# A change to a kernel

A Trainium2 kernel in Tile. Each change is traced through the code before it is run; then its result is given, and at the end why.

## The inputs

From the reference program:

~~~python
D_MODEL = 1024
BATCH = 1
SEQ = 512
DEPTH = 2
MLSTM_HEADS = 4
MLSTM_DH = 64
MLSTM_CHUNK = 64
CONV_K = 4
HGRN_HEADS = 4
HGRN_DK = 64
HGRN_DV = 64
HGRN_CHUNK = 32
SWA_Q_HEADS = 8
SWA_KV_HEADS = 2
SWA_DH = 64
WINDOW = 128
ROPE_THETA = 500000.0
ROT_DIM = SWA_DH // 4
D_FF = 4 * D_MODEL
PLE_DIM = 256
EPS = 1e-6
MLSTM_W = MLSTM_HEADS * MLSTM_DH
HGRN_KW = HGRN_HEADS * HGRN_DK
HGRN_VW = HGRN_HEADS * HGRN_DV
SWA_QW = SWA_Q_HEADS * SWA_DH
SWA_KVW = SWA_KV_HEADS * SWA_DH
MIX_W = MLSTM_W + HGRN_VW + SWA_QW
IN_SPLITS = (MLSTM_W, MLSTM_W, MLSTM_W, MLSTM_W, MLSTM_HEADS, MLSTM_HEADS,
             HGRN_KW, HGRN_KW, HGRN_VW, HGRN_VW, SWA_QW, SWA_KVW, SWA_KVW)
IN_W = 4 * MLSTM_W + 2 * MLSTM_HEADS + 2 * HGRN_KW + 2 * HGRN_VW + SWA_QW + 2 * SWA_KVW
HEAD_DIM = 64
MIX_WIDTH = D_MODEL
A_HEADS = 4
DIFF_QK_DIM = HEAD_DIM // 2
DIFF_V_DIM = HEAD_DIM
B_HEADS = 6
C_HEADS = 6
DILATED_PATTERNS = ((128, 1), (512, 4), (2048, 16))
Q_BLOCK = 128
D_FF_2 = 2816
def setup_inputs(seed=0):
    out = dict(first_inputs(seed))
    for name, value in second_inputs(seed + 1).items():
        if name != "x":
            out[name + "_2"] = value
    return out
def setup_inputs(seed=0):
    import zlib
    import numpy as np
    out = dict(_drawn_inputs(seed))
    spreads = {}
    factors = {'mlstm_conv_b': 6.907,
     'mlstm_norm_g': 3.499,
     'hgrn_lb_logits': 8.0,
     'hgrn_norm_g': 3.157,
     'swa_q_norm_g': 8.0,
     'swa_k_norm_g': 8.0,
     'swa_sinks': 5.84,
     'ple_norm_g': 7.245,
     'ple_post_norm_g': 2.716,
     'b_mod_2': 4.057,
     'g_attn_2': 8.0,
     'diff_lambda_2': 8.0,
     'subln_g_2': 36.64,
     'forget_bias_2': 30.765,
     'g_mlp_2': 8.0,
     'conv_b_2': 8.0,
     'g_final_2': 8.308}
    for name, (base, spread) in spreads.items():
        noise = np.random.default_rng([zlib.crc32(name.encode()), seed]).standard_normal(out[name].shape)
        drawn = base * np.exp(spread * noise) if base else spread * noise
        out[name] = jnp.asarray(drawn.astype(out[name].dtype))
    for name, factor in factors.items():
        out[name] = (out[name] * factor).astype(out[name].dtype)
    return out
~~~

## The kernel

This version passes the check below. Parts that the changes do not touch are left out, as marked.

~~~python
import math
from contextlib import ExitStack, contextmanager
import numpy as np
import concourse.bass as bass
import concourse.tile as tile
from concourse import mybir
F32 = mybir.dt.float32
F32R = mybir.dt.float32r
BF16 = mybir.dt.bfloat16
I32 = mybir.dt.int32
AF = mybir.ActivationFunctionType
ALU = mybir.AluOpType
# ... lines 13 to 15 left out
P = 128
S = 512
NT = S // P
D = 1024
NF = D // P
DEPTH = 2
EPS = 1e-6
SUB_EPS = 1e-5
BIG = -1.0e30
HSLOT = 1056
FULL = (slice(0, S),)
HALVES = (slice(0, S // 2), slice(S // 2, S))
# ... lines 28 to 35 left out
NF2 = DFF2 // P
CH2 = (6, 6, 5, 5)
def _rows(ap, shape):
    return ap.broadcast_to(shape)
class Builder:
    def __init__(self, ctx, tc, d, out, cfg=None):
        self.tc, self.nc, self.d, self.out = tc, tc.nc, d, out
        self.cfg = cfg or {}
        nc = self.nc
        pool = lambda n, **k: ctx.enter_context(tc.tile_pool(name=n, bufs=1, **k))
        self.cp, self.gp, self.wp = pool("cp"), pool("gp"), pool("wp")
        self.pp, self.dp = pool("pp", space=PSUM), pool("dp", space=DRAM)
        cp = self.cp
        self.sets = ("A", "B")
        self.nmm, self.banks = 0, ("mm",)
        self.x = []
        for i in range(NF):
            t = cp.tile([P, S], F32, name=f"x{i}")
            nc.sync.dma_start(t, d["xT"][:, i * S:(i + 1) * S])
            self.x.append(t)
        self.ident = cp.tile([P, P], F32, name="ident")
        nc.gpsimd.dma_start(self.ident, d["c_ident"])
# ... lines 58 to 63 stand in the diff
        return self.gp.tile([P, S], dt, name="slot" + which, tag=which, bufs=16)
    @contextmanager
    def wide(self):
        self.banks = ("mm", "S", "T")
        yield
        self.banks = ("mm",)
    def mm(self):
        self.nmm += 1
        return self.ps(self.banks[self.nmm % len(self.banks)])
    def tmp(self, pool):
        return pool.tile([P, S], F32, name="tmp", tag="tmp", bufs=4)
    def ps(self, tag, shape=(P, S), name=None):
        bufs = {'mm': 3, 'S': 2, 'T': 2, 'o': 1}[tag]
        return self.pp.tile(list(shape), F32, name=name or "ps_" + tag, tag="ps_" + tag, bufs=bufs)
    def rsqrt(self, pool, out, src, scale, eps, n, name, part=P):
        nc = self.nc
        v = pool.tile([P, n], F32, name=name + "_v", tag="rs_v%d" % n, bufs=2)[:part]
        t = pool.tile([P, n], F32, name=name + "_t", tag="rs_t%d" % n, bufs=2)[:part]
        nc.vector.tensor_scalar(v, src, scale, eps, ALU.mult, ALU.add)
        oi = out.bitcast(I32)
        nc.vector.tensor_scalar(oi, v.bitcast(I32), 1, None, ALU.arith_shift_right)
        nc.vector.tensor_scalar(oi, oi, -1, 0x5F3759DF, ALU.mult, ALU.add)
        for _ in range(3):
            nc.vector.tensor_tensor(t, out, out, ALU.mult)
            nc.vector.scalar_tensor_tensor(t, t, -0.5, v, ALU.mult, ALU.mult)
            nc.vector.scalar_tensor_tensor(out, t, 1.5, out, ALU.add, ALU.mult)
    def split(self, hi, lo, src, eng=None):
# ... lines 91 to 108 stand in the diff
        for i, (ah, al, bh, bl) in enumerate(prs):
            nc.tensor.matmul(out, ah, bh, start=i == 0, stop=False)
            nc.tensor.matmul(out, ah, bl, start=False, stop=False)
            nc.tensor.matmul(out, al, bh, start=False, stop=i == n - 1)
# ... lines 113 to 164 stand in the diff
        if bc:
# ... lines 166 to 182 stand in the diff
        nc = self.nc
        pos = pool.tile([P, NT], I32, name="pos")
        nc.gpsimd.dma_start(pos, self.d["posT"])
# ... lines 186 to 216 left out
        r3 = r.rearrange("p (t f) -> p t f", f=8)
        c3_ = rc.rearrange("p (t f) -> p t f", f=8)
        nc.scalar.activation(self.cc[:, :, 0:8], c3_, AF.Sin)
# ... lines 220 to 242 stand in the diff
            nc.gpsimd.dma_start(t, self.d["row1"][l, off:off + n].partition_broadcast(P))
            return t
        def tok_sink(off, n, dst):
            b = bias(off, n)
            return lambda t, pt: nc.vector.scalar_tensor_tensor(dst(t), pt, rt[:, t:t + 1], b, ALU.mult, ALU.add)
        yf = {}
        def feat_sink(base):
            def sink(m, pt, sl):
                j = base + m
                if j < 4:
                    t = self.slot(Y)
                    y = t
                else:
                    t = mp.tile([P, S + 4], F32, name=f"yf{j}")
                    y = t[:, 4:S + 4]
                nc.vector.tensor_tensor(y, pt, R, ALU.mult)
                nc.scalar.activation(y, y, AF.Identity, bias=fv[:, j:j + 1])
                yf[j] = t
            return sink
        def feat(g):
            self.feat_group(self.wload("w_f1", l * 4 + g, 8 * 256), 8, 2, act, feat_sink(2 * g))
        ysw = [mp.tile([P, 768], F32, name=f"ysw{t}") for t in range(NT)]
        for g in range(3):
            w = self.wload("w_t1", l * 3 + g, 8 * 256)
# ... lines 267 to 294 left out
        sp = ctx.enter_context(self.pool(f"ml{l}"))
        ml = self.mlstm(l, mp, sp, yf, yv, yg, fv, fb)
        next(ml)
        for _ in range(9):
            next(hg)
        for _ in range(4):
            next(ml)
        gh = row[:, 0:512]
        nc.vector.tensor_scalar(gh, gh, 0.5, None, ALU.mult)
        for name, off, dst, silu in (("w_hg1", O_HG, gg, True), ("w_mo1", O_MO, gm, False)):
            w = self.wload(name, l, 8 * 256)
            b = bias(off, 256)
            def gate_sink(t, pt, b=b, dst=dst, silu=silu):
                z = dst[t]
                nc.vector.scalar_tensor_tensor(z, pt, rt[:, t:t + 1], b, ALU.mult, ALU.add)
                th = self.tmp(mp)[:, 0:256]
                nc.scalar.activation(th, z, AF.Tanh, scale=0.5)
                if silu:
                    nc.vector.scalar_tensor_tensor(th, th, 1.0, z, ALU.add, ALU.mult)
                    nc.vector.tensor_tensor(z, th, gh[:, 256:512], ALU.mult)
                else:
                    nc.vector.scalar_tensor_tensor(z, th, 1.0, gh[:, 0:256], ALU.add, ALU.mult)
            self.tok_group(w, 8, 256, act, gate_sink)
        sub = lambda y, i: [y[t][:, i * P:i * P + P] for t in range(NT)]
        sink = lambda m, pt, sl: nc.vector.tensor_tensor(self.x[m][:, sl], self.x[m][:, sl], pt, ALU.add)
        act = [self.to_feat(X, sub(ysw, i), "S") for i in range(4)]
        for g in range(2):
            self.feat_group(self.wload("w_oa1", l * 2 + g, 4 * 512), 4, 4, act, sink, 4 * g)
        for _ in hg:
            pass
        self.hgrn_out(gg)
        act = [self.to_feat(X, sub(gg, i)) for i in range(2)]
        self.feat_group(self.wload("w_oh1", l, 2 * 1024), 2, 8, act, sink)
# ... lines 328 to 334 stand in the diff
        for t in range(NT):
            nc.tensor.transpose(pt[:, t * P:t * P + P], src[t], self.ident)
        h, lo = self.slot(which, F32R), self.slot(which, F32R)
        self.split(h, lo, pt)
        return h, lo
    def swa(self, l, mp, sp, ysw, row):
# ... lines 341 to 347 left out
        for t in range(NT):
            for a, b in ((0, 8), (8, 10)):
                sq = self.tmp(mp)[:, 0:(b - a) * 64]
                nc.scalar.activation(sq, ysw[t][:, a * 64:b * 64], AF.Square)
                nc.vector.tensor_reduce(ssq[:, t * 10 + a:t * 10 + b], sq.rearrange("p (h e) -> p h e", e=64),
                                        AX.X, ALU.add)
        rr = sp.tile([P, NT * 10], F32, name="sw_r")
        self.rsqrt(sp, rr, ssq, 1.0 / 64, EPS, NT * 10, "sw")
# ... lines 356 to 380 left out
        for t in range(NT):
            k0 = max(0, t - 1) * P
            w = (t + 1) * P - k0
            tt = slice(t * P, t * P + P)
# ... lines 385 to 392 left out
                pt = self.ps("S")[:, :w]
# ... lines 394 to 419 left out
    def hgrn(self, l, mp, yf, yhi):
        nc = self.nc
        X, Y = self.sets
        sp = mp
# ... lines 424 to 439 left out
        tmp = lambda: self.tmp(mp)
# ... lines 441 to 443 left out
        for i in range(2):
# ... lines 445 to 463 left out
            th = tmp()
# ... lines 465 to 468 left out
            ee = sp.tile([P, NT], F32, name=f"hg_ee{i}")
# ... lines 470 to 481 left out
            kt = sp.tile([P, 3 * P], F32, name=f"hg_kt{i}")
            nc.scalar.copy(kt, pt[:, 0:3 * P])
            q_.append(q); k_.append(k); G_.append(G); qG.append(qg); kt_.append(kt); eE.append(ee)
        st = [[None] + [sp.tile([P, P], F32, name=f"hg_st{i}{c}") for c in range(3)] for i in range(2)]
# ... lines 486 to 499 left out
        A = [self.slot(Y) for h in range(4)]
# ... lines 501 to 506 left out
        for lev in range(8):
            h = 64 >> lev
            ops = []
            for i in range(2):
                if lev < 7:
# ... lines 512 to 515 left out
                    if h > 1:
                        mid = g4[:, :, 0, h - 1:h].broadcast_to([P, ns, h])
# ... lines 518 to 532 left out
                pt = self.ps("S")
# ... lines 534 to 573 left out
        for u in range(2):
            sq = tmp()
# ... lines 576 to 587 left out
    def mlstm(self, l, mp, sp, yf, yv, yg, fv, fb):
        nc = self.nc
        X, Y = self.sets
        pi, pf = self.ps("T"), self.ps("T")
        for t in range(NT):
            tt = slice(t * P, t * P + P)
# ... lines 594 to 599 left out
        B, nm = f, e
# ... lines 601 to 604 left out
        nc.scalar.activation(e, e, AF.Ln, bias=one)
# ... lines 606 to 611 left out
        md = self.dp.tile([1, 4 * S], F32, name=f"ml_md{l}")
        nc.gpsimd.dma_start(md.rearrange("o (h s) -> (o h) s", h=4), M)
        pc = self.ps("T")
        for t in range(NT):
            tt = slice(t * P, t * P + P)
# ... lines 617 to 622 left out
        cw, cb = fv[:, 8:24], fv[:, 24:28]
# ... lines 624 to 629 left out
        qk = {}
        for i in (0, 2, 1, 3):
# ... lines 632 to 638 left out
            th = sp.tile([P, S], F32, name="ml_W", tag="ml_W", bufs=2)
# ... lines 640 to 647 left out
        for h in range(4):
# ... lines 649 to 656 left out
            for j in range(NT):
                w = S - j * P
                js = slice(j * P, j * P + P)
# ... lines 660 to 664 left out
                if j < NT - 1:
                    nc.scalar.activation(W[:, P:w], Mb[:, j * P + P:S], AF.Exp, bias=aj, scale=-1.0)
                Pj = sp.tile([P, w], F32, name=f"ml_P{j}", tag=f"ml_P{j}", bufs=1)
                nc.vector.tensor_tensor(Pj, pt, W, ALU.mult)
                Ps.append(Pj)
            po = self.ps("T")
# ... lines 671 to 674 left out
            nc.scalar.copy(nS[:, :, h, :], po[:, 0:264].rearrange("p (t e) -> p t e", e=66))
            yield
    def mlstm_out(self, mp, sp, gm):
# ... lines 678 to 685 left out
        for u in range(2):
            sq = self.tmp(mp).rearrange("p (a e) -> p a e", e=64)
            nc.scalar.activation(sq, num[:, u * 8:u * 8 + 8, 0:64], AF.Square)
            nc.vector.tensor_reduce(ssq[:, u * 8:u * 8 + 8], sq, AX.X, ALU.add)
# ... lines 690 to 692 left out
        self.rsqrt(sp, rs, ssq, 1.0 / 64, EPS, 16, "ml")
        nc.vector.tensor_tensor(rs, rs, r, ALU.mult)
        for t in range(NT):
            for h in range(4):
# ... lines 697 to 710 stand in the diff
            def sink(m, pt, sl):
# ... lines 712 to 719 stand in the diff
                self.feat_group(self.wload("w_up1", l * 16 + c * 2 + g, 8 * 256), 8, 2, act, sink)
            acts[c] = out
# ... lines 722 to 738 stand in the diff
            self.mod_part(l, fp, (c - 1) * 6, c * 6)
            down(c - 1)
        pe = []
# ... lines 742 to 771 stand in the diff
        th = pool.tile([P, D], F32, name="sc_th", tag="wm", bufs=2)
        nc.scalar.activation(th, self.sc, AF.Tanh, scale=0.5)
        nc.vector.scalar_tensor_tensor(self.sc, th, 1.0, self.sc, ALU.add, ALU.mult)
        nc.vector.tensor_scalar(self.sc, self.sc, 0.5, None, ALU.mult)
    def mod_part(self, l, pool, j0, j1):
        nc = self.nc
        for j in range(j0, j1):
            w = pool.tile([P, D], F32, name="wm", tag="wm", bufs=2)
            nc.sync.dma_start(w, self.d["w_mod"][l][:, j * D:j * D + D])
            nc.vector.tensor_tensor_reduce(w, w, self.sc, 1.0, 0.0, ALU.mult, ALU.add, accum_out=self.mod[l][:, j:j + 1])
    def block2_consts(self, pool):
        nc = self.nc
        lv = lambda n, w: self.load_vec(pool, n, None, [P, w], n)
        self.c_caus = lv("c_caus", S)
        self.c_dil = lv("c_dil", S)
        self.ra = lv("c_ropea", NT * 64)
        self.rb = lv("c_ropeb", NT * 128)
        self.identb = pool.tile([P, P], BF16, name="identb")
# ... lines 790 to 822 stand in the diff
        a = mp.tile([P, 256], F32, name="rp_a", tag="rp_a", bufs=6)[:, :w]
        b = mp.tile([P, 256], F32, name="rp_b", tag="rp_b", bufs=2)[:, :w]
        hv = lambda ap: ap.rearrange("p (h e) -> p h e", e=2 * half)
        base = t * 4 * half
        bc = lambda lo, hi: tab[:, base + lo:base + hi].unsqueeze(1).broadcast_to([P, nh, hi - lo])
        p3, a3, b3 = hv(pt), hv(a), hv(b)
        nc.vector.tensor_tensor(a3, p3, bc(0, 2 * half), ALU.mult)
        nc.vector.tensor_tensor(b3[:, :, 0:half], p3[:, :, half:], bc(2 * half, 3 * half), ALU.mult)
        nc.vector.tensor_tensor(b3[:, :, half:], p3[:, :, 0:half], bc(3 * half, 4 * half), ALU.mult)
        nc.gpsimd.tensor_tensor(a, a, b, ALU.add)
        return a
    def rope_proj(self, mp, w, act, tab, half, dst):
        nc = self.nc
        a = {}
        def sink(t, pt):
            a[t] = self.rope_group(mp, pt, t, tab, half, 128 // half)
        self.tok_group(w, 8, 256, act, sink)
        for f in range(2):
            tp = self.ps("mm")
            for t in range(NT):
                nc.tensor.transpose(tp[:, t * P:t * P + P], a[t][:, f * P:f * P + P], self.ident)
            nc.scalar.copy(dst[f], tp)
    def softmax_block(self, mp, q, k, t, in1, scale, tri=False, row=None):
        nc = self.nc
        w = (t + 1) * P
        pt = self.ps("S")[:, :w]
        nc.tensor.matmul(pt, q[:, t * P:w], k[:, 0:w], start=True, stop=not tri,
                         tile_position=None if row is None else (row, 0))
# ... lines 851 to 853 left out
        st = mp.tile([P, 2], F32, name="at_st", tag="at_st", bufs=8)
        nc.vector.tensor_tensor_reduce(s, pt, in1, 1.0, -3.0e38, ALU.add, ALU.max, accum_out=st[:, 0:1])
        nc.vector.tensor_scalar(st[:, 0:1], st[:, 0:1], -scale, None, ALU.mult)
        nc.scalar.activation(s, s, AF.Exp, bias=st[:, 0:1], scale=scale, accum_out=st[:, 1:2])
        return s, st[:, 1:2]
    def pv(self, mp, s, t, po, v):
        nc = self.nc
        w = (t + 1) * P
        tp = self.ps("T")
        for c in range(t + 1):
            nc.tensor.transpose(tp[:, c * P:c * P + P], s[:, c * P:c * P + P], self.ident)
        pT = mp.tile([P, S], F32, name="at_pT", tag="at_pT", bufs=3)[:, :w]
# ... lines 866 to 884 stand in the diff
            self.tok_group(w, 8, cn, act, lambda t, pt: nc.scalar.copy(yc[t][:, c0:c0 + cn], pt))
        pf = self.ps("o")
        for t in range(NT):
            nc.tensor.transpose(pf[0:6, t * P:t * P + P], yc[t][:, 384:390], self.ident)
# ... lines 889 to 895 left out
        nc.scalar.activation(e, e, AF.Ln, bias=one)
        nc.vector.scalar_tensor_tensor(f, f, 0.0, e, ALU.min, ALU.subtract)
        nc.vector.tensor_tensor_scan(f, self.ones[0:6, 0:1].broadcast_to([6, S]), f, 0.0, ALU.mult, ALU.add)
# ... lines 899 to 901 left out
        for t in reversed(range(NT)):
            po = self.ps("o")
            den = mp.tile([P, 6], F32, name="at_den", tag="at_den", bufs=2)
            for h in range(6):
# ... lines 906 to 909 left out
                s, dn = self.softmax_block(mp, qk[h // 2][b:b + 64], qk[3 + h // 2][b:b + 64], t, fbt[:, :w], 0.125, True)
# ... lines 911 to 953 left out
        def attend(t):
            po = self.ps("o")
            den = mp.tile([P, 4], F32, name="df_den", tag="df_den", bufs=2)
            for h in range(4):
                m0 = 2 * h
                b0, b1 = (m0 % 4) * 32, (m0 % 4) * 32 + 32
                qt, kt = qka[m0 // 4], qka[2 + m0 // 4]
# ... lines 961 to 971 left out
            sq = self.tmp(mp)[:, 0:256].rearrange("p (h e) -> p h e", e=64)
            nc.scalar.activation(sq, o3, AF.Square)
            ssq = mp.tile([P, 4], F32, name="df_ssq", tag="df_ssq", bufs=2)
            nc.vector.tensor_reduce(ssq, sq, AX.X, ALU.add)
            r = mp.tile([P, 4], F32, name="df_r", tag="df_r", bufs=2)
            self.rsqrt(mp, r, ssq, 1.0 / 64, SUB_EPS, 4, "df")
# ... lines 978 to 980 left out
        yo = [self.slot(X)[:, 0:256] for t in range(NT)]
        wo = None
        def sink(m, pt, sl):
            nc.vector.scalar_tensor_tensor(self.x[m][:, sl], pt, mod[:, 16 + m:17 + m], self.x[m][:, sl],
                                           ALU.mult, ALU.add)
        for sl in HALVES:
            ts = range(sl.start // P, sl.stop // P)
            for t in ts:
                attend(t)
            if wo is None:
                for g in range(4):
                    self.feat_group(self.wload("w_oa2", l * 4 + g, 6 * 256), 6, 2, act, sink, 2 * g)
                wo = self.wload("w_ob2", l, 2 * 1024)
                aa = [(self.slot(Y, F32R), self.slot(Y, F32R)) for _ in range(2)]
            for i in range(2):
                pt = self.ps("T")[:, 0:S // 2]
                for u, t in enumerate(ts):
# ... lines 998 to 1059 stand in the diff
def build(tc, d, out, cfg=None):
# ... lines 1061 to 1086 stand in the diff
    for c in widths:
        g = w[:, o:o + c].reshape(K // P, P, c).transpose(1, 0, 2)
        if kind == "f":
            g = g.reshape(P, K // P, c // P, P).transpose(0, 2, 1, 3)
        out.append(g.reshape(P, -1))
# ... lines 1092 to 1096 left out
def pack(inp):
    a = {k: np.asarray(v) for k, v in inp.items()}
    f = {}
    f["xT"] = a["x"][0].T.reshape(NF, P, S).transpose(1, 0, 2).reshape(P, -1)
    f["pT"] = a["p"][:, 0].transpose(0, 2, 1).reshape(DEPTH, 2, P, S).transpose(0, 2, 1, 3).reshape(DEPTH, P, -1)
    f["posT"] = a["positions"][0].reshape(NT, P).T
    f["vec1"] = np.stack([np.concatenate([_feat(a[n][l]) for n in
                                          ("in_norm_g", "mlp_norm_g", "ple_norm_g", "ple_post_norm_g")], 1)
                          for l in range(DEPTH)])
    off = np.cumsum([0, 256, 256, 256, 256, 4, 4, 256, 256, 256, 256, 512, 128, 128])
    cols = {n: np.arange(off[i], off[i + 1]) for i, n in
            enumerate(("mq", "mk", "mv", "mo", "mi", "mf", "hq", "hf", "hi", "hg", "sq", "sk", "sv"))}
    perm = np.concatenate([np.arange(h * 64, h * 64 + 64) for h in SWA_ORDER])
    cols["sq"] = cols["sq"][perm]
    tok = np.concatenate([cols[n] for n in ("sq", "sk", "sv", "mv", "mi", "mf", "hi", "mo", "hg")])
    feat = np.concatenate([cols[n] for n in ("hf", "hq", "mq", "mk")])
    w_t, w_mv, w_hi, w_mo, w_hg, w_f, w_oa, w_oh, w_ob, w_up, w_dn, w_pp, w_pg = ([] for _ in range(13))
    row, rowg, fe = [], [], []
    for l in range(DEPTH):
# ... lines 1116 to 1130 left out
        cw = a["mlstm_conv_w"][l].reshape(4, 4, P).transpose(2, 1, 0).reshape(P, 16)
# ... lines 1132 to 1145 left out
    n2 = {n: [] for n in ("w_c2", "w_va2", "w_vb2", "w_b2", "w_bv2", "w_a2", "w_av2", "w_oa2", "w_ob2", "w_up2", "w_dn2_6",
                          "w_dn2_5", "row2", "conv2")}
    for l in range(DEPTH):
# ... lines 1149 to 1157 left out
        wo = a["w_out_2"][l]
# ... lines 1159 to 1209 left out
~~~

## The check

Each version is built for the chip and then run in the instruction-level simulator with its race detector on. The run must end, and the outputs must be finite and agree with the reference within bounds. A version can fail by a data race, a semaphore race, a deadlock, NaN or inf, wrong values, a read of memory that it has not written, or a refusal by the build. The simulator fills memory that was never written with NaN and refuses most reads of bytes that still belong to an earlier tile. Tile gives a tile its slot at its first write; tiles of one tag take their slots in the order in which the code first writes them, while other ready work may be reordered; a deadlock over slots is found when the kernel is built. The race detector takes semaphore waits and drains, with what follows from them, as order. Queue order serves between TensorE's matmuls and transposes, except in the row-tile case below; on another engine it does not order a compute instruction's write after an earlier compute instruction's read, whatever the distance. It also counts as data races, when nothing orders them, two engines on one PSUM bank and 32-partition quadrant, reads included; two matmuls from different row tiles of one tiling mode into one bank and quadrant; and two Pool instructions in which different Q7 cores both read or both write the same 16 partitions, the cores being counted from each operand's start partition. A wait on an engine's compute instruction covers its earlier compute instructions. Most reads of SBUF or PSUM bytes last written under another tensor's name are refused, padding included.

## Change 1, to the kernel above

~~~diff
--- before.py
+++ after.py
@@ -58,6 +58,8 @@
         self.ones = cp.tile([P, P], F32, name="ones")
         nc.vector.memset(self.ones, 1.0)
         self.mod = [cp.tile([P, 48], F32, name=f"mod{l}") for l in range(DEPTH)]
+        self.v1 = [self.load_vec(cp, "vec1", l, [P, 32], f"vec1_{l}", eng=nc.scalar) for l in range(DEPTH)]
+        self.v2 = [self.load_vec(cp, "vec2", l, [P, 64], f"vec2_{l}") for l in range(DEPTH)]
     def pool(self, name):
         return self.tc.tile_pool(name=name, bufs=1, reuse_waits="tile")
     def slot(self, which, dt=F32):
@@ -91,18 +93,31 @@
         nc = self.nc
         nc.scalar.copy(hi, src)
         nc.vector.tensor_tensor(lo, src, hi.bitcast(F32), ALU.subtract)
-    def wload(self, name, idx, n):
+    def wload(self, name, idx, n, pool=None):
         nc, wp = self.nc, self.wp
-        hs = []
+        hs, step = [], n // 2
         with self.tc.high_priority():
             for j in range(2):
-                raw = wp.tile([P, HSLOT], F32, name="wr", tag="wr", bufs=3)[:, :n // 2]
-                nc.sync.dma_start(raw, self.d[name][idx][:, j * n // 2:(j + 1) * n // 2])
-                hi = wp.tile([P, HSLOT], F32R, name="wh", tag="wh", bufs=4)[:, :n // 2]
-                lo = wp.tile([P, HSLOT], F32R, name="wl", tag="wl", bufs=4)[:, :n // 2]
-                self.split(hi, lo, raw)
-                hs.append((hi, lo))
-        return hs
+                raw = wp.tile([P, HSLOT], F32, name="wr", tag="wr", bufs=3)[:, :step]
+                nc.sync.dma_start(raw, self.d[name][idx][:, j * step:(j + 1) * step])
+                if pool is None:
+                    hi = wp.tile([P, HSLOT], F32R, name="wh", tag="wh", bufs=4)[:, :step]
+                    lo = wp.tile([P, HSLOT], F32R, name="wl", tag="wl", bufs=4)[:, :step]
+                    self.split(hi, lo, raw)
+                    hs.append((hi, lo))
+                    continue
+                for o in range(0, step, S):
+                    c = min(S, step - o)
+                    hi, lo = self.mtile(pool)
+                    self.split(hi[:, :c], lo[:, :c], raw[:, o:o + c])
+                    hs.append((hi, lo))
+        if pool is None:
+            return lambda o, c: tuple(t[:, o % step:o % step + c] for t in hs[o // step])
+        per = -(-step // S)
+        return lambda o, c: tuple(t[:, o % step % S:o % step % S + c] for t in hs[o // step * per + o % step // S])
+    def mtile(self, pool):
+        return (pool.tile([P, S], F32R, name="m_h", tag="m_h", bufs=self.nm),
+                pool.tile([P, S], F32R, name="m_l", tag="m_l", bufs=self.nm))
     def mm3(self, out, prs):
         nc = self.nc
         n = len(prs)
@@ -113,52 +128,47 @@
     def feat_group(self, w, kt, ng, act, sink, m0=0, parts=FULL):
         for sl in parts:
             for m in range(ng):
-                wh, wl = w[m // (ng // 2)]
-                o = (m % (ng // 2)) * kt * P
                 pt = self.mm()[:, :sl.stop - sl.start]
-                self.mm3(pt, [(wh[:, o + k * P:o + k * P + P], wl[:, o + k * P:o + k * P + P],
-                               act[k][0][:, sl], act[k][1][:, sl]) for k in range(kt)])
+                self.mm3(pt, [w((m * kt + k) * P, P) + (act[k][0][:, sl], act[k][1][:, sl]) for k in range(kt)])
                 sink(m0 + m, pt, sl)
     def tok_group(self, w, kt, c, act, sink):
         for t in range(NT):
             pt = self.mm()[:, :c]
             tt = slice(t * P, t * P + P)
-            prs = []
-            for k in range(kt):
-                wh, wl = w[k // (kt // 2)]
-                o = (k % (kt // 2)) * c
-                prs.append((act[k][0][:, tt], act[k][1][:, tt], wh[:, o:o + c], wl[:, o:o + c]))
-            self.mm3(pt, prs)
+            self.mm3(pt, [(act[k][0][:, tt], act[k][1][:, tt]) + w(k * c, c) for k in range(kt)])
             sink(t, pt)
-    def norm_stats(self, pool, xs, n, eps, name, parts=FULL, tag="n_R"):
-        nc = self.nc
-        acc = pool.tile([P, S], F32, name=name + "_acc", tag="n_acc", bufs=1)
-        R = pool.tile([P, S], F32, name=name + "_R", tag=tag, bufs=1)
-        rt = pool.tile([P, NT], F32, name=name + "_rt", tag="n_rt", bufs=2)
+    def norm_stats(self, pool, xs, n, eps, sl, R, rt):
+        nc = self.nc
+        acc = pool.tile([P, S], F32, name="n_acc", tag="n_acc", bufs=1)
+        ts = range(sl.start // P, sl.stop // P)
+        w = sl.stop - sl.start
+        for i, x in enumerate(xs):
+            if i == 0:
+                nc.scalar.activation(acc[:, sl], x[:, sl], AF.Square)
+                continue
+            sq = self.tmp(pool)
+            nc.scalar.activation(sq[:, sl], x[:, sl], AF.Square)
+            if i < len(xs) - 1:
+                nc.vector.tensor_tensor(acc[:, sl], sq[:, sl], acc[:, sl], ALU.add)
+        pt = self.ps("o")
+        for t in ts:
+            tt = slice(t * P, t * P + P)
+            nc.tensor.matmul(pt[:, t:t + 1], acc[:, tt], self.ones[:, 0:1], start=True, stop=False)
+            nc.tensor.matmul(pt[:, t:t + 1], sq[:, tt], self.ones[:, 0:1], start=False, stop=True)
+        rv = rt[:, ts[0]:ts[-1] + 1]
+        self.rsqrt(pool, rv, pt[:, ts[0]:ts[-1] + 1], 1.0 / n, eps, len(ts), "n")
+        dg = self.tmp(pool)
+        for t in ts:
+            nc.vector.tensor_scalar(dg[:, t * P:t * P + P], self.ident, rt[:, t:t + 1], None, ALU.mult)
+        pr = self.ps("o")
+        nc.tensor.matmul(pr[:, :w], self.ones, dg[:, sl], start=True, stop=True)
+        nc.scalar.copy(R[:, sl], pr[:, :w])
+    def norm_R(self, pool, xs, tag="n_R", parts=FULL):
+        R = pool.tile([P, S], F32, name=tag, tag=tag, bufs=1)
+        rt = pool.tile([P, NT], F32, name="n_rt", tag="n_rt", bufs=2)
         for sl in parts:
-            ts = range(sl.start // P, sl.stop // P)
-            w = sl.stop - sl.start
-            for i, x in enumerate(xs):
-                if i == 0:
-                    nc.scalar.activation(acc[:, sl], x[:, sl], AF.Square)
-                    continue
-                sq = self.tmp(pool)
-                nc.scalar.activation(sq[:, sl], x[:, sl], AF.Square)
-                if i < len(xs) - 1:
-                    nc.vector.tensor_tensor(acc[:, sl], sq[:, sl], acc[:, sl], ALU.add)
-            pt = self.ps("o")
-            for t in ts:
-                tt = slice(t * P, t * P + P)
-                nc.tensor.matmul(pt[:, t:t + 1], acc[:, tt], self.ones[:, 0:1], start=True, stop=False)
-                nc.tensor.matmul(pt[:, t:t + 1], sq[:, tt], self.ones[:, 0:1], start=False, stop=True)
-            self.rsqrt(pool, rt[:, ts[0]:ts[-1] + 1], pt[:, ts[0]:ts[-1] + 1], 1.0 / n, eps, len(ts), name)
-            dg = self.tmp(pool)
-            for t in ts:
-                nc.vector.tensor_scalar(dg[:, t * P:t * P + P], self.ident, rt[:, t:t + 1], None, ALU.mult)
-            pr = self.ps("o")
-            nc.tensor.matmul(pr[:, :w], self.ones, dg[:, sl], start=True, stop=True)
-            nc.scalar.copy(R[:, sl], pr[:, :w])
-        return R, rt
+            self.norm_stats(pool, xs, D, EPS, sl, R, rt)
+        return R
     def load_vec(self, pool, name, idx, shape, tag, bufs=1, dt=F32, bc=None, eng=None):
         t = pool.tile(shape, dt, name=tag, tag=tag, bufs=bufs)
         src = self.d[name] if idx is None else self.d[name][idx]
@@ -166,17 +176,45 @@
             src = src.partition_broadcast(bc)
         (eng or self.nc.gpsimd).dma_start(t, src)
         return t
-    def hsplit(self, which, g):
-        nc = self.nc
-        act = []
+    def hsplit(self, act, g, sl):
+        nc = self.nc
         for i in range(NF):
-            h, l = self.slot(which, F32R), self.slot(which, F32R)
-            nc.scalar.activation(h, self.x[i], AF.Copy, scale=g[:, i:i + 1])
-            nc.vector.scalar_tensor_tensor(l, self.x[i], g[:, i:i + 1], h.bitcast(F32), ALU.mult, ALU.subtract)
-            act.append((h, l))
-        return act
+            h, l = act[i][0][:, sl], act[i][1][:, sl]
+            nc.scalar.activation(h, self.x[i][:, sl], AF.Copy, scale=g[:, i:i + 1])
+            nc.vector.scalar_tensor_tensor(l, self.x[i][:, sl], g[:, i:i + 1], h.bitcast(F32), ALU.mult, ALU.subtract)
+    def pairs(self, sets):
+        return [(self.slot(w, F32R), self.slot(w, F32R)) for w in sets]
+    def pre_scaled(self, g, sets, R=None, rt=None):
+        st = {}
+        def half(pool, sl, all_=False):
+            if not st:
+                st["act"] = self.pairs(sets)
+                st["R"] = R if R is not None else pool.tile([P, S], F32, name="n_R", tag="n_R", bufs=1)
+                st["rt"] = rt if rt is not None else pool.tile([P, NT], F32, name="n_rt", tag="n_rt", bufs=2)
+            self.hsplit(st["act"], g, sl)
+            self.norm_stats(pool, self.x, D, EPS, sl, st["R"], st["rt"])
+        half.st = st
+        return half
+    def pre_normed(self, g, shift, sets):
+        st, nc = {}, self.nc
+        def half(pool, sl):
+            if not st:
+                st["act"] = self.pairs(sets)
+            R = pool.tile([P, S], F32, name="n_R", tag="n_R", bufs=1)
+            rt = pool.tile([P, NT], F32, name="n_rt", tag="n_rt", bufs=2)
+            self.norm_stats(pool, self.x, D, EPS, sl, R, rt)
+            for i in range(NF):
+                h, l = st["act"][i][0][:, sl], st["act"][i][1][:, sl]
+                t = self.tmp(pool)[:, sl]
+                nc.vector.scalar_tensor_tensor(t, self.x[i][:, sl], g[:, i:i + 1], R[:, sl], ALU.mult, ALU.mult)
+                nc.scalar.activation(h, t, AF.Identity, bias=shift[:, i:i + 1])
+                nc.vector.scalar_tensor_tensor(l, t, shift[:, i:i + 1], h.bitcast(F32), ALU.add, ALU.subtract)
+        half.st = st
+        return half
     def block1_consts(self, pool):
         nc, d = self.nc, self.d
+        self.R1 = pool.tile([P, S], F32, name="R1")
+        self.rt1 = pool.tile([P, NT], F32, name="rt1")
         self.c_swam = self.load_vec(pool, "c_swam", None, [P, 256], "c_swam")
         self.c_lvl = self.load_vec(pool, "c_lvl", None, [P, 7 * 64], "c_lvl", dt=I32)
     def rope1(self, pool):
@@ -220,23 +258,32 @@
         nc.scalar.activation(self.ss[:, :, 8:16], r3, AF.Sin)
         nc.vector.tensor_copy(self.cc[:, :, 8:16], self.cc[:, :, 0:8])
         nc.vector.tensor_scalar(self.ss[:, :, 0:8], self.ss[:, :, 8:16], -1.0, None, ALU.mult)
-    def block1_layer(self, l):
+    def pre_in1(self, l):
+        X, _ = self.sets if l == 0 else self.sets[::-1]
+        return self.pre_scaled(self.v1[l][:, 0:8], (X,) * NF, self.R1, self.rt1)
+    def block1_layer(self, l, nxt):
+        if l == 0:
+            pre = self.pre_in1(0)
+            with self.pool("st") as sp:
+                for sl in FULL:
+                    pre(sp, sl)
+        else:
+            pre = self.pre1
+        _, Y = self.sets
         with self.pool(f"b1m{l}") as mp:
-            self.mixers1(l, mp)
+            mid = self.pre_scaled(self.v1[l][:, 8:16], (Y,) * NF, self.R1, self.rt1)
+            self.mixers1(l, mp, pre.st["act"], mid)
         if self.cfg.get("stop") == ("mix1", l):
             return
-        with self.pool(f"b1f{l}") as fp:
-            with self.wide():
-                self.mlp1(l, fp)
+        with self.pool(f"b1f{l}") as fp, self.wide():
+            self.mlp1(l, fp, mid.st["act"], nxt)
         self.sets = self.sets[::-1]
-    def mixers1(self, l, mp):
+    def mixers1(self, l, mp, act, nxt):
         nc = self.nc
         X, Y = self.sets
-        vec = self.load_vec(mp, "vec1", l, [P, 32], "vec1", eng=nc.scalar)
+        R, rt = self.R1, self.rt1
         fv = self.load_vec(mp, "feat1", l, [P, 28], "feat1")
         fb = self.load_vec(mp, "fbias1", l, [4, 1], "fbias1")
-        act = self.hsplit(X, vec[:, 0:8])
-        R, rt = self.norm_stats(mp, self.x, D, EPS, "n1")
         row = self.load_vec(mp, "row1g", l, [P, ROW1G], "row1g", bc=P)
         def bias(off, n):
             t = mp.tile([P, 264], F32, name="brow", tag="brow", bufs=2)[:, :n]
@@ -328,7 +375,10 @@
         self.mlstm_out(mp, sp, gm)
         ctx.close()
         act = [self.to_feat(X, sub(gm, i)) for i in range(2)]
-        self.feat_group(self.wload("w_ob1", l, 2 * 1024), 2, 8, act, sink)
+        wo = self.wload("w_ob1", l, 2 * 1024)
+        for sl in HALVES:
+            self.feat_group(wo, 2, 8, act, sink, 0, (sl,))
+            nxt(mp, sl)
     def to_feat(self, which, src, tag="T"):
         nc = self.nc
         pt = self.ps(tag)
@@ -697,14 +747,13 @@
                 g = gm[t][:, h * 64:h * 64 + 64]
                 nc.vector.scalar_tensor_tensor(g, nS[:, t, h, 0:64], rs[:, t * 4 + h:t * 4 + h + 1], g,
                                                ALU.mult, ALU.mult)
-    def mlp1(self, l, fp):
+    def mlp1(self, l, fp, act, nxt):
         nc, d = self.nc, self.d
         X, Y = self.sets
-        vec = self.load_vec(fp, "vec1", l, [P, 32], "vec1")
-        act = self.hsplit(Y, vec[:, 8:16])
-        R, _ = self.norm_stats(fp, self.x, D, EPS, "n2")
-        R2 = R
-        nc.scalar.activation(R2, R, AF.Square)
+        vec = self.v1[l]
+        self.nm = 8
+        R2 = self.R1
+        nc.scalar.activation(R2, R2, AF.Square)
         acts = {}
         def up(c):
             out = []
@@ -712,8 +761,7 @@
                 r = self.tmp(fp)
                 nc.scalar.activation(r, pt, AF.Relu)
                 nc.vector.tensor_tensor(r, r, r, ALU.mult)
-                h = fp.tile([P, S], F32R, name="m_h", tag="m_h", bufs=8)
-                lo = fp.tile([P, S], F32R, name="m_l", tag="m_l", bufs=8)
+                h, lo = self.mtile(fp)
                 self.split(h, lo, r)
                 out.append((h, lo))
             for g in range(2):
@@ -722,17 +770,22 @@
         self.silu_c(fp)
         yt = lambda: fp.tile([P, S], F32, name="yacc", tag="yacc", bufs=NF)
         yacc = [yt() for m in range(NF)]
+        pre = self.pre_scaled(vec[:, 16:24], (X,) * NF)
         def down(c):
             def sink(m, pt, sl):
                 if c == 0:
                     nc.scalar.copy(yacc[m], pt)
                 else:
-                    nc.vector.tensor_tensor(yacc[m], yacc[m], pt, ALU.add)
+                    nc.vector.tensor_tensor(yacc[m][:, sl], yacc[m][:, sl], pt, ALU.add)
                 if c == 7:
-                    nc.vector.tensor_tensor(yacc[m], yacc[m], R2, ALU.mult)
-                    nc.vector.tensor_tensor(self.x[m], self.x[m], yacc[m], ALU.add)
-            for g in range(2):
-                self.feat_group(self.wload("w_dn1", l * 16 + c * 2 + g, 4 * 512), 4, 4, acts[c], sink, 4 * g)
+                    nc.vector.tensor_tensor(yacc[m][:, sl], yacc[m][:, sl], R2[:, sl], ALU.mult)
+                    nc.vector.tensor_tensor(self.x[m][:, sl], self.x[m][:, sl], yacc[m][:, sl], ALU.add)
+            ws = [self.wload("w_dn1", l * 16 + c * 2 + g, 4 * 512) for g in range(2)]
+            for sl in HALVES if c == 7 else FULL:
+                for g in range(2):
+                    self.feat_group(ws[g], 4, 4, acts[c], sink, 4 * g, (sl,))
+                if c == 7:
+                    pre(fp, sl)
         up(0)
         for c in range(1, 8):
             up(c)
@@ -742,30 +795,38 @@
         for k in range(2):
             raw = self.tmp(fp)
             nc.gpsimd.dma_start(raw, d["pT"][l][:, k * S:k * S + S])
-            h = fp.tile([P, S], F32R, name="p_h", tag="m_h", bufs=8)
-            lo = fp.tile([P, S], F32R, name="p_l", tag="m_l", bufs=8)
+            h, lo = self.mtile(fp)
             self.split(h, lo, raw)
             pe.append((h, lo))
         self.mod_part(l, fp, 42, 48)
+        self.mod_done(l)
         down(7)
-        act = self.hsplit(X, vec[:, 16:24])
+        act, R = pre.st["act"], pre.st["R"]
         ee = [yt() for m in range(NF)]
         self.feat_group(self.wload("w_pp1", l, 2 * 1024), 2, 8, pe, lambda m, pt, sl: nc.scalar.copy(ee[m], pt))
-        R, _ = self.norm_stats(fp, self.x, D, EPS, "n3")
         def gsink(m, pt, sl):
             z = self.tmp(fp)[:, sl]
             nc.vector.tensor_tensor(z, pt, R[:, sl], ALU.mult)
             nc.scalar.activation(z, z, AF.Tanh, scale=0.5)
             nc.vector.scalar_tensor_tensor(ee[m][:, sl], z, 1.0, ee[m][:, sl], ALU.add, ALU.mult)
             nc.vector.tensor_tensor(self.x[m][:, sl], self.x[m][:, sl], ee[m][:, sl], ALU.add)
-        Re, _ = self.norm_stats(fp, ee, D, EPS, "ne", tag="n_Re")
-        gh = fp.tile([P, 8], F32, name="gpost_h")
-        nc.vector.tensor_scalar(gh, vec[:, 24:32], 0.5, None, ALU.mult)
+        Re = self.norm_R(fp, ee, "n_Re")
+        gh = vec[:, 24:32]
+        nc.vector.tensor_scalar(gh, gh, 0.5, None, ALU.mult)
         for m in range(NF):
             nc.vector.scalar_tensor_tensor(ee[m], ee[m], gh[:, m:m + 1], Re, ALU.mult, ALU.mult)
-        for g in range(4):
-            self.feat_group(self.wload("w_pg1", l * 4 + g, 8 * 256), 8, 2, act, gsink, 2 * g,
-                            HALVES if l == DEPTH - 1 and g == 3 else FULL)
+        ws = [self.wload("w_pg1", l * 4 + g, 8 * 256, fp if g >= 2 else None) for g in range(4)]
+        for sl in HALVES:
+            for g in range(4):
+                self.feat_group(ws[g], 8, 2, act, gsink, 2 * g, (sl,))
+            if nxt:
+                nxt(fp, sl)
+    def mod_done(self, l):
+        nc, mod, vec = self.nc, self.mod[l], self.v2[l]
+        nc.vector.tensor_tensor(mod, mod, vec[:, 16:64], ALU.add)
+        nc.vector.scalar_tensor_tensor(mod[:, 8:16], mod[:, 8:16], 1.0, vec[:, 0:8], ALU.add, ALU.mult)
+        nc.vector.scalar_tensor_tensor(mod[:, 32:40], mod[:, 32:40], 1.0, vec[:, 8:16], ALU.add, ALU.mult)
+        nc.vector.tensor_scalar(mod[:, 40:48], mod[:, 40:48], 0.5, None, ALU.mult)
     def silu_c(self, pool):
         nc = self.nc
         self.sc = self.load_vec(pool, "c_row", None, [P, D], "sc", bc=P)
@@ -790,33 +851,16 @@
         nc.scalar.copy(self.identb, self.ident)
         self.trib = pool.tile([P, P], BF16, name="trib")
         nc.scalar.copy(self.trib, self.c_caus[:, 3 * P:])
-    def norm_mod(self, pool, which, g, shift, name):
-        nc = self.nc
-        act = [(self.slot(which, F32R), self.slot(which, F32R)) for _ in range(NF)]
-        for sl in HALVES:
-            R, _ = self.norm_stats(pool, self.x, D, EPS, name, (sl,))
-            for i in range(NF):
-                h, l = act[i][0][:, sl], act[i][1][:, sl]
-                t = self.tmp(pool)[:, sl]
-                nc.vector.scalar_tensor_tensor(t, self.x[i][:, sl], g[:, i:i + 1], R[:, sl], ALU.mult, ALU.mult)
-                nc.scalar.activation(h, t, AF.Identity, bias=shift[:, i:i + 1])
-                nc.vector.scalar_tensor_tensor(l, t, shift[:, i:i + 1], h.bitcast(F32), ALU.add, ALU.subtract)
-        return act
-    def block2_layer(self, l):
-        nc = self.nc
+    def pre_in2(self, l):
+        return self.pre_normed(self.mod[l][:, 8:16], self.mod[l][:, 0:8], ("B",) * NF)
+    def block2_layer(self, l, pre, nxt):
+        mid = self.pre_normed(self.mod[l][:, 32:40], self.mod[l][:, 24:32], ("B",) * 6 + ("A",) * 2)
         with self.pool(f"b2m{l}") as mp:
-            vec = self.load_vec(mp, "vec2", l, [P, 64], "vec2")
-            mod = self.mod[l]
-            nc.vector.tensor_tensor(mod, mod, vec[:, 16:64], ALU.add)
-            nc.vector.scalar_tensor_tensor(mod[:, 8:16], mod[:, 8:16], 1.0, vec[:, 0:8], ALU.add, ALU.mult)
-            nc.vector.scalar_tensor_tensor(mod[:, 32:40], mod[:, 32:40], 1.0, vec[:, 8:16], ALU.add, ALU.mult)
-            nc.vector.tensor_scalar(mod[:, 40:48], mod[:, 40:48], 0.5, None, ALU.mult)
-            self.mixers2(l, mp)
+            self.mixers2(l, mp, pre.st["act"], mid)
         if self.cfg.get("stop") == ("mix2", l):
             return
-        with self.pool(f"b2f{l}") as fp:
-            with self.wide():
-                self.mlp2(l, fp)
+        with self.pool(f"b2f{l}") as fp, self.wide():
+            self.mlp2(l, fp, mid.st["act"], nxt)
     def rope_group(self, mp, pt, t, tab, half, nh):
         nc = self.nc
         w = nh * 2 * half
@@ -866,19 +910,20 @@
         nc.scalar.copy(pT, tp[:, :w])
         for c in range(t + 1):
             nc.tensor.matmul(po, pT[:, c * P:c * P + P], v(c), start=c == 0, stop=c == t)
-    def mixers2(self, l, mp):
-        nc = self.nc
-        X, Y = self.sets
+    def mixers2(self, l, mp, act, nxt):
+        nc = self.nc
+        X, Y = "B", "A"
         mod = self.mod[l]
         lam_init = 0.8 - 0.6 * math.exp(-0.3 * l)
         row = self.load_vec(mp, "row2", l, [P, ROW2], "row2", bc=P)
         fb = self.load_vec(mp, "fbias2", l, [6, 1], "fbias2")
-        act = self.norm_mod(mp, X, mod[:, 8:16], mod[:, 0:8], "n4")
         qk = [self.slot(Y) for m in range(6)]
-        for g in range(3):
-            w = self.wload("w_c2", l * 3 + g, 8 * 256)
-            self.feat_group(w, 8, 2, act, lambda m, pt, sl: nc.scalar.copy(qk[m][:, sl], pt), 2 * g,
-                            HALVES if g == 0 else FULL)
+        ws = [self.wload("w_c2", l * 3 + g, 8 * 256) for g in range(2)]
+        qk_sink = lambda m, pt, sl: nc.scalar.copy(qk[m][:, sl], pt)
+        for sl in HALVES:
+            for g in range(2):
+                self.feat_group(ws[g], 8, 2, act, qk_sink, 2 * g, (sl,))
+        self.feat_group(self.wload("w_c2", l * 3 + 2, 8 * 256), 8, 2, act, qk_sink, 4)
         yc = [mp.tile([P, 390], F32, name=f"yc{t}") for t in range(NT)]
         for name, c0, cn in (("w_va2", 0, 196), ("w_vb2", 196, 194)):
             w = self.wload(name, l, 8 * cn)
@@ -998,62 +1043,83 @@
                     nc.tensor.transpose(pt[:, u * P:u * P + P], yo[t][:, i * P:i * P + P], self.ident)
                 self.split(aa[i][0][:, sl], aa[i][1][:, sl], pt)
             self.feat_group(wo, 2, 8, aa, sink, 0, (sl,))
-    def mlp2(self, l, fp):
-        nc = self.nc
-        X, Y = self.sets
+            nxt(mp, sl)
+    def mlp2(self, l, fp, act, nxt):
+        nc = self.nc
         mod = self.mod[l]
+        self.nm = 12
         cv = self.load_vec(fp, "conv2", l, [P, 4 * NF2], "conv2")
-        act = self.norm_mod(fp, Y, mod[:, 32:40], mod[:, 24:32], "n5")
         acts = {}
         offs = np.cumsum((0,) + CH2)
+        chunk = [c for c in range(len(CH2)) for _ in range(CH2[c])]
+        def up1(j, w, parts):
+            cw = cv[:, 4 * j:4 * j + 4]
+            gp = fp.tile([P, S + 2], F32, name="c_g", tag="c_g", bufs=2)
+            z = self.tmp(fp)
+            h, lo = self.mtile(fp)
+            nc.gpsimd.memset(gp[:, 0:2], 0.0)
+            def sink(m, pt, sl):
+                a, b = sl.start, sl.stop
+                zz = z[:, sl]
+                if m == 0:
+                    nc.scalar.copy(gp[:, a + 2:b + 2], pt)
+                    nc.vector.tensor_scalar(zz, gp[:, a:b], cw[:, 0:1], cw[:, 3:4], ALU.mult, ALU.add)
+                    nc.vector.scalar_tensor_tensor(zz, gp[:, a + 1:b + 1], cw[:, 1:2], zz, ALU.mult, ALU.add)
+                    nc.vector.scalar_tensor_tensor(zz, gp[:, a + 2:b + 2], cw[:, 2:3], zz, ALU.mult, ALU.add)
+                    th = self.tmp(fp)[:, sl]
+                    nc.scalar.activation(th, zz, AF.Tanh, scale=0.5)
+                    nc.vector.scalar_tensor_tensor(zz, th, 1.0, zz, ALU.add, ALU.mult)
+                else:
+                    nc.vector.tensor_tensor(zz, zz, pt, ALU.mult)
+                    self.split(h[:, sl], lo[:, sl], zz)
+            for sl in parts:
+                yield lambda: self.feat_group(w, 8, 2, act, sink, 0, (sl,))
+            acts.setdefault(chunk[j], []).append((h, lo))
         def up(c):
-            out = []
-            for j in range(offs[c], offs[c + 1]):
-                w = self.wload("w_up2", l * NF2 + j, 8 * 256)
-                cw = cv[:, 4 * j:4 * j + 4]
-                gp = fp.tile([P, S + 2], F32, name="c_g", tag="c_g", bufs=2)
-                z = self.tmp(fp)
-                h = fp.tile([P, S], F32R, name="m_h", tag="m_h", bufs=12)
-                lo = fp.tile([P, S], F32R, name="m_l", tag="m_l", bufs=12)
-                nc.gpsimd.memset(gp[:, 0:2], 0.0)
-                def sink(m, pt, sl):
-                    a, b = sl.start, sl.stop
-                    zz = z[:, sl]
-                    if m == 0:
-                        nc.scalar.copy(gp[:, a + 2:b + 2], pt)
-                        nc.vector.tensor_scalar(zz, gp[:, a:b], cw[:, 0:1], cw[:, 3:4], ALU.mult, ALU.add)
-                        nc.vector.scalar_tensor_tensor(zz, gp[:, a + 1:b + 1], cw[:, 1:2], zz, ALU.mult, ALU.add)
-                        nc.vector.scalar_tensor_tensor(zz, gp[:, a + 2:b + 2], cw[:, 2:3], zz, ALU.mult, ALU.add)
-                        th = self.tmp(fp)[:, sl]
-                        nc.scalar.activation(th, zz, AF.Tanh, scale=0.5)
-                        nc.vector.scalar_tensor_tensor(zz, th, 1.0, zz, ALU.add, ALU.mult)
-                    else:
-                        nc.vector.tensor_tensor(zz, zz, pt, ALU.mult)
-                        self.split(h[:, sl], lo[:, sl], zz)
-                self.feat_group(w, 8, 2, act, sink, 0, HALVES if j == 0 else FULL)
-                out.append((h, lo))
-            acts[c] = out
+            js = range(offs[c], offs[c + 1])
+            if c == 0:
+                two = [up1(j, self.wload("w_up2", l * NF2 + j, 8 * 256), HALVES) for j in js[:2]]
+                for sl in HALVES:
+                    for u in two:
+                        next(u)()
+                for u in two:
+                    next(u, None)
+                js = js[2:]
+            for j in js:
+                for u in up1(j, self.wload("w_up2", l * NF2 + j, 8 * 256), FULL):
+                    u()
         def down(c):
             def sink(m, pt, sl):
                 nc.vector.scalar_tensor_tensor(self.x[m][:, sl], pt, mod[:, 40 + m:41 + m], self.x[m][:, sl],
                                                ALU.mult, ALU.add)
-            for g in range(4):
-                w = self.wload(f"w_dn2_{CH2[c]}", l * CH2.count(CH2[c]) * 4 + (c % 2) * 4 + g, CH2[c] * 256)
-                self.feat_group(w, CH2[c], 2, acts[c], sink, 2 * g, HALVES if c == 3 and g == 3 else FULL)
+            kt = CH2[c]
+            ld = lambda g: self.wload(f"w_dn2_{kt}", l * CH2.count(kt) * 4 + (c % 2) * 4 + g, kt * 256,
+                                      fp if c == 3 and g >= 2 else None)
+            if c < 3:
+                for g in range(4):
+                    self.feat_group(ld(g), kt, 2, acts[c], sink, 2 * g)
+                return
+            ws = [ld(g) for g in range(4)]
+            for sl in HALVES:
+                for g in range(4):
+                    self.feat_group(ws[g], kt, 2, acts[c], sink, 2 * g, (sl,))
+                if nxt:
+                    nxt(fp, sl)
         up(0)
         for c in range(1, 4):
             up(c)
             down(c - 1)
         down(3)
-    def final(self, pool):
-        nc = self.nc
-        g = self.load_vec(pool, "gfin", None, [P, 8], "gfin")
-        for sl in HALVES:
-            R, _ = self.norm_stats(pool, self.x, D, EPS, "nf", (sl,))
+    def final(self):
+        nc = self.nc
+        g = self.load_vec(self.cp, "gfin", None, [P, 8], "gfin")
+        def half(pool, sl):
+            R = self.norm_R(pool, self.x, parts=(sl,))
             for i in range(NF):
-                o = pool.tile([P, S // 2], F32, name="fo", tag="fo", bufs=8)
+                o = self.tmp(pool)[:, sl]
                 nc.vector.scalar_tensor_tensor(o, self.x[i][:, sl], g[:, i:i + 1], R[:, sl], ALU.mult, ALU.mult)
                 nc.sync.dma_start(self.out[:, i * S + sl.start:i * S + sl.stop], o)
+        return half
     def dump(self):
         for i in range(NF):
             self.nc.sync.dma_start(self.out[:, i * S:(i + 1) * S], self.x[i])
@@ -1061,26 +1127,27 @@
     with ExitStack() as ctx:
         b = Builder(ctx, tc, d, out, cfg)
         cfg = cfg or {}
+        l1, l2 = cfg.get("l1", [0, 1]), cfg.get("l2", [0, 1])
+        fin = None if cfg.get("nofinal") else b.final()
+        pre = b.pre_in2(l2[0]) if l2 else None
         with b.pool("b1c") as pool:
             b.c1 = pool
             b.block1_consts(pool)
-            for l in cfg.get("l1", range(DEPTH)):
-                b.block1_layer(l)
-        if cfg.get("l1") == []:
-            with b.pool("md") as pool:
-                b.silu_c(pool)
-                for l in range(DEPTH):
-                    b.mod_part(l, pool, 0, 48)
+            for l in l1:
+                if l == l1[-1]:
+                    nxt = pre or fin
+                else:
+                    nxt = b.pre1 = b.pre_in1(l + 1)
+                b.block1_layer(l, nxt)
         with b.pool("b2c") as pool:
-            if cfg.get("l2", [0]):
+            if l2:
                 b.block2_consts(pool)
-            for l in cfg.get("l2", range(DEPTH)):
-                b.block2_layer(l)
+            for l in l2:
+                nxt = fin if l == l2[-1] else b.pre_in2(l + 1)
+                b.block2_layer(l, pre, nxt)
+                pre = nxt
         if cfg.get("nofinal"):
             b.dump()
-        else:
-            with b.pool("fin") as pool:
-                b.final(pool)
 def _grp(w, widths, kind):
     K, N = w.shape
     out, o = [], 0
~~~

### Trace

1. The hunks, in the diff's order:
 - `__init__`: `v1` and `v2` are loaded once into `cp`.
 - `wload` returns a lookup. With `pool` it splits into [P, 512] tiles of tags `m_h`/`m_l` with `bufs=self.nm`.
 - `feat_group`/`tok_group` call that lookup.
 - `norm_stats` works on one slice into a given `R`, `rt`; `norm_R` wraps it.
 - `hsplit` works per half; `pairs`, `pre_scaled`, `pre_normed` are new and take 16 slots of tags `A`/`B`.
 - `block1_consts` gains `R1`, `rt1`; `pre_in1`, `block1_layer` and `mixers1` pass `act` and `nxt`.
 - The end of `mixers1` runs `w_ob1` by halves, with `nxt` after each half.
 - `mlp1`: `nm = 8`, `R2 = self.R1`, `down(7)` by halves, all four `w_pg1` groups held, `nxt` after each half; `mod_done`.
 - `pre_in2`, `block2_layer`, `mixers2`: sets fixed at `"B", "A"`.
 - `mlp2`: `nm = 12`, `up1` generators, `down(3)` by halves.
 - `final` becomes a half function; `build` chains everything.

2. Does the lookup return the same columns? For `w_pg1`, n = 2048, step = 1024, per = 2. Offset 0 gives tile 0, column 0. Offset 640 gives `0*2 + 640//512` = tile 1, column 128. Offset 1920 gives `1*2 + 896//512` = tile 3, column 384. For kt = 5, n = 1280, step = 640, per = 2: offset 1152 gives tile `2 + 1` = 3, column 0, and that chunk has c = 128. No 128-wide slice crosses a tile. The indices hold.

3. Are the constants written before they are read? `self.mod[l]` is sliced in `pre_in2` when `build` starts, but slicing reads nothing. `half` reads it only after `mod_part(l, fp, 42, 48)` and `self.mod_done(l)`, which stand before `down(7)`. For l = 0 and l = 1 both come before block 2. `R1` is squared in place by `nc.scalar.activation(R2, R2, AF.Square)`, after `mid` has written both halves; the next layer rewrites it after `down(7)` has read it. This closes.

4. Slots in block 1, layer 0. `self.sets` is `("A", "B")`.
 - `pre_in1(0)` takes 16 of A.
 - `mid` takes `(Y,) * NF` = 16 of B, at its first call, after the first half of `w_ob1`; that group's own operands come from `to_feat(X, ...)`, 4 of A.
 - The PLE operands `pre = self.pre_scaled(vec[:, 16:24], (X,) * NF)` take 16 of A.
 - `nxt` is `pre_in1(1)`, built while the sets are still `("A", "B")`, so `[::-1]` gives X = B.
 During the `w_pg1` halves A holds the PLE operands and B receives the next layer's. B's `mid` tiles were last read in `up(7)`. No collision.

5. Slots in block 1, layer 1. After layer 0, `self.sets = self.sets[::-1]` makes `("B", "A")`.
 - The input is in B, which agrees with step 4.
 - `mid` takes `(Y,)` = 16 of A.
 - The PLE operands take `(X,)` = 16 of B.
 - `nxt = pre or fin` is `pre_in2(0)`, whose sets are `("B",) * NF`: 16 of B.
 `slot` has `bufs=16`, and 8 (h, l) pairs are 16 tiles. So when `nxt(fp, HALVES[0])` first writes, all 16 slots of B hold the PLE operands. Who still reads them? The loop `for sl in HALVES: for g in range(4): self.feat_group(ws[g], 8, 2, act, gsink, ...)` reads all eight pairs again, columns 256 to 511, in its second trip, after that `nxt`.

6. Can the scheduler pass this by running the second trip first? `nxt` executes, per i, `t = self.tmp(pool)[:, sl]`, a vector write of t, then `nc.scalar.activation(h, t, ...)`. The pool is `fp`, tag `tmp`, `bufs=4`. h of i = 0 waits for a slot of B, so t of i = 0 stays live. t of i = 1, 2, 3 may be written and then hold the remaining three. t of i = 4 to 7 wait behind them.
 The second trip's `gsink` opens with `z = self.tmp(fp)[:, sl]`, the same tag, and its first write comes later in code order than those t tiles. So z cannot be written and no sink of the second trip can drain its PSUM tile.

7. Could the matmuls alone finish and free B? The second trip has 4 x 2 = 8 accumulation groups, each reading all eight pairs. `wide` rotates over `mm`, `S`, `T` with 3 + 2 + 2 = 7 PSUM tiles. Eight consecutive groups put at least two on each tag; with three on `S` or `T`, or three on `mm` and `S`, the third on a 2-buffer tag waits. Seven tiles cannot hold eight undrained groups in any phase. The last group therefore never runs, and it reads every PLE pair, so not one slot of B is released. The cycle is: h(0) of `pre_in2` → PLE operands → last `w_pg1` group → PSUM drain by `gsink` → z of tag `tmp` → t(4) → t(0) → h(0).

8. The rest of `mlp1`: the held weights. g = 0 and 1 fill `wh`/`wl`, 2 x 2 = 4 of 4. g = 2 and 3 take 4 each of `m_h`, 8 of `nm = 8`; the earlier `acts[7]` and `pe` tiles end with `down(7)` and `w_pp1`. This fits.

9. `mixers2`'s end: `mid` takes 12 of B beside 4 `yo` tiles, 16 in all; in A it takes 4 beside the 4 `aa` tiles and whatever the left-out lines still hold. The printed tiles fit.

10. `mlp2`, `down(3)`: kt = `CH2[3]` = 5. `acts[3]` holds 5 `m_h` tiles, read in both halves. For g = 2 and 3, `range(0, 640, 512)` gives 2 chunks per half-load, 4 per g, 8 together. 5 + 8 = 13 against `nm = 12`. The thirteenth is g = 3's chunk for offset 1152, read at m = 1, k = 4 of the first half. No earlier tile can be freed: `acts[3]` and g = 2's chunks are needed again in the second half, which follows that group's sink and `nxt` only in code order, yet g = 3 itself needs all 5 of `acts[3]` and its own missing chunk. A second slot cycle stands here.

11. Weighing: both faults are slot cycles, fixed by counts and not by timing, and the one in layer 1 of block 1 comes first. A cycle over slots is found when the kernel is built, before any value or race can be seen. The forecast is a deadlock at the build, with B's 16 slots asked for while the PLE operands still fill them.

Verdict before the run: it deadlocks (chance of passing: 3 in 100).

### Result

The version deadlocked.

~~~text
DeadlockException: Deadlock detected!
Tile wh_14031 (needed by I-14033, InstTensorCopy from kernel.py::94) is waiting for a slot of tag 'wh' (without tag= or offset=, a tile's tag is its name) of pool 'wp' (bufs=4); all of that tag's slots are held by wh_13799, wh_13805, wh_13811, wh_13817.
Tile wr_14103 (needed by I-14104, InstDMACopy from kernel.py::102) is waiting for a slot of tag 'wr' (without tag= or offset=, a tile's tag is its name) of pool 'wp' (bufs=3); all of that tag's slots are held by wr_14029, wr_14035, wr_14097.
Tile ps_S_13626 (needed by I-13627, InstMatmult from kernel.py::125) is waiting for a slot of tag 'ps_S' (without tag= or offset=, a tile's tag is its name) of pool 'pp' (bufs=2); all of that tag's slots are held by ps_S_13446, ps_S_13536.
Tile ps_T_13656 (needed by I-13657, InstMatmult from kernel.py::125) is waiting for a slot of tag 'ps_T' (without tag= or offset=, a tile's tag is its name) of pool 'pp' (bufs=2); all of that tag's slots are held by ps_T_13476, ps_T_13566.
Tile n_R_13365 (needed by I-13413, InstTensorCopy from kernel.py::165) is waiting for a slot of tag 'n_R' (without tag= or offset=, a tile's tag is its name) of pool 'b1f1' (bufs=1); all of that tag's slots are held by n_R_12641.
If the tiles on a line above must be live at the same time, raise bufs= for their tag or give some of them another tag.
  line 1272, in kernel: with tile.TileContext(nc, schedule_with_timeline_sim=True) as tc:
~~~

## Trying a fix

In pool `b1f1`, `n_R_13365` waits for `n_R_12641`; `n_R` has `bufs=1`. The holder is the PLE `R` from `pre_scaled`, read by `gsink` in both `w_pg1` halves. The waiter is the `R` that `pre_in2(0)` makes in `nxt(fp, sl)` after the first half. Its `t` tiles need it, and the second half's `z` comes later on tag `tmp`, so `gsink` cannot run; `ps_S` and `ps_T` fill, and `wh` stays held. No step names `n_R`. Steps 5 and 10 name further cycles: B asked for twice, and 5 + 8 `m_h` tiles against 12. Needed are a separate `R`, a free set and room for g = 3. `self.R1`, set A and A again supply them without new memory.

~~~diff
--- before.py
+++ after.py
@@ -117,4 +117,6 @@
         return lambda o, c: tuple(t[:, o % step % S:o % step % S + c] for t in hs[o // step * per + o % step // S])
     def mtile(self, pool):
+        if isinstance(pool, str):
+            return self.slot(pool, F32R), self.slot(pool, F32R)
         return (pool.tile([P, S], F32R, name="m_h", tag="m_h", bufs=self.nm),
                 pool.tile([P, S], F32R, name="m_l", tag="m_l", bufs=self.nm))
@@ -771,5 +773,5 @@
         yt = lambda: fp.tile([P, S], F32, name="yacc", tag="yacc", bufs=NF)
         yacc = [yt() for m in range(NF)]
-        pre = self.pre_scaled(vec[:, 16:24], (X,) * NF)
+        pre = self.pre_scaled(vec[:, 16:24], ("A",) * NF, self.R1)
         def down(c):
             def sink(m, pt, sl):
@@ -1095,5 +1097,5 @@
             kt = CH2[c]
             ld = lambda g: self.wload(f"w_dn2_{kt}", l * CH2.count(kt) * 4 + (c % 2) * 4 + g, kt * 256,
-                                      fp if c == 3 and g >= 2 else None)
+                                      (None, None, fp, "A")[g] if c == 3 else None)
             if c < 3:
                 for g in range(4):
~~~

`R1` is reused by halves: each half's `R2` is read before PLE overwrites it, and `gsink` reads that half before `nxt` may. PLE takes A after `up(7)`, leaving B for `nxt` in both layers. In `down(3)` 5 + 4 = 9 `m_h` tiles fit 12; g = 3 adds 8 slots to A, at most 4 others being live. No tag grows. The risks are left-out slot users in `mixers2` and an SBUF total that cannot be counted here; most printed counts close. Chance of passing: 77 in 100.

The patched version passed the check.

The pass confirms that the three edits together close the build deadlock; it tests no edit alone and was not on a chip. For the check the patch cures the fault and keeps every overlap by halves. "Steps 5 and 10 name further cycles" is false for step 10: 13 tiles against 12 likely resolve when a later group frees two, so moving g = 3 to set A was likely not needed. It costs 8 slots of A during `down(3)`.

## Why change 1 failed

The rule comes from the code and the check's text: tiles of one tag are first written in code order, so a tile whose last reader comes after the next tile's first write in a single-buffered tag can block its own release. Before the change the `w_pg1` loop ended before any later stage asked for statistics or operands, so the PLE tiles had no successor waiting among their readers. The same rule governs set B: 16 slots cannot hold 16 PLE tiles still to be read and 16 new ones. The message does not name that clash, and no run shows it alone.

On a chip. The build stops while the instructions are being ordered, so no program exists and nothing reaches a chip.

The trace in hindsight. Right outcome, by another clash than the one reported. Step 5 found the right loop and a real conflict over B, which the patched version also removes, but no step counted `n_R`.

Step 6 is false: "t of i = 1, 2, 3 may be written". Every `t`, i = 0 included, reads R, which cannot be written, so h(0) is not yet the blocker. Step 7's PSUM count agrees with the message, but its cycle through t(4), t(0) and h(0) falls with step 6: the message lists no wait on `tmp` or on set B.

Step 10's count of 13 against 12 is right, but "No earlier tile can be freed" is false. The second half's g = 2, m = 0 group stands five groups after the blocked one and so on another PSUM tag. Its sink needs no `tmp` tile, so it can likely run and free two tiles. Step 11's "both faults are slot cycles" falls with it. The patched version moves the g = 3 chunks to set A, so its pass does not test this count.

To carry over. When the next stage's first half is moved between two halves of a loop, count every tag that both stages use, single-buffer statistics tiles as well as operand slots, against what the second half still reads. A count above `bufs` deadlocks only where those readers must themselves wait for the moved stage, as `gsink` does here because its `z` comes after the `t` tiles on tag `tmp`; readers that are free to run ahead release their tiles.
